# Decoder layers mixing RWKV, gated linear attention and paged softmax attention

A Trainium2 kernel in Tile, and a series of changes to it. Each change is traced through the code, then its result is given.

For each layer, DMAs on the sync queue stream weight tiles into a three-slot staging tag; ScalarE and VectorE split each tile into a high and a low part, and TensorE sums three products per 128 by 128 block in PSUM. The mixers `rwkv`, `gla` and `moba` are Python generators that `bg.step()` advances between the halves of each projection, so their instructions are interleaved with the projections. Their PSUM tiles come from the tags `"br"` with two slots and `"bg"` with four, beside the two banks of `pmm`. In `rwkv` the 16 by 16 diagonal blocks pass through the DRAM tile `md`, so that each partition inverts one block, and through `td` on the way back. The framework tracks the accesses to every tile and generates the waits between engines and DMAs.

## The inputs

The reference program's inputs, by name, type and shape:

~~~text
x_prompt: float32 [1, 256, 1024]
x_sample: float32 [8, 1, 1024]
cache_k: float32 [2, 20, 128, 8, 64]
cache_v: float32 [2, 20, 128, 8, 64]
page_table: int32 [8, 2]
state_gla: float32 [2, 8, 4, 64, 128]
state_wkv: float32 [2, 8, 8, 64, 64]
state_shift: float32 [2, 8, 1792]
w_in: float32 [2, 1024, 7952]
b_gate: float32 [2, 3, 1024]
gla_gk_up: float32 [2, 16, 256]
gla_gk_bias: float32 [2, 256]
gla_norm_w: float32 [2, 128]
rwkv_mu: float32 [2, 1792]
rwkv_w0: float32 [2, 512]
rwkv_w_up: float32 [2, 64, 512]
rwkv_a0: float32 [2, 512]
rwkv_a_up: float32 [2, 64, 512]
rwkv_g_up: float32 [2, 128, 512]
rwkv_k_k: float32 [2, 512]
rwkv_k_a: float32 [2, 512]
rwkv_r_k: float32 [2, 8, 64]
rwkv_ln_w: float32 [2, 512]
rwkv_ln_b: float32 [2, 512]
w_branch: float32 [2, 3, 512, 1024]
w_out: float32 [2, 1024, 1024]
ln1_g: float32 [2, 1024]
ln1_b: float32 [2, 1024]
w_up: float32 [2, 1024, 4096]
w_down: float32 [2, 4096, 1024]
ln2_g: float32 [2, 1024]
ln2_b: float32 [2, 1024]
~~~

## The kernel

This version passes the check below. Parts that the changes do not touch are left out, as marked.

~~~python
import math
from contextlib import ExitStack
import numpy as np
import concourse.bass as bass
import concourse.tile as tile
from concourse import mybir
from concourse._compat import with_exitstack
F32 = mybir.dt.float32
F32R = mybir.dt.float32r
I32 = mybir.dt.int32
AF = mybir.ActivationFunctionType
OP = mybir.AluOpType
AX = mybir.AxisListType
ALL = slice(None)
PSUM = bass.MemoryType.PSUM
D = 1024
T = 256
NS = 8
N = T + NS
W = 512
FF = 4096
PROJ = 1792
KT = D // 128
PAGE = 128
KAPPA = 0.606531
SPLITS = (256, 256, 512, 16, 512, 512, 512, 512, PROJ, 3 * D)
NCHUNK = 146
NBIG = {"f": 12, "r": 9}
HH = "rrrrfffg"
NT1 = {"f": 8, "r": 5, "g": 7}
NT2 = {"f": 3, "r": 6, "g": 13}
NBK = {"r": 2, "g": 4}
OWN = {"rwkv": "r", "samples": "r", "gla": "g", "moba": "g"}
NST = 3
NWP = 6
ND = 11
YK = 2
PRM = {}
# ... lines 39 to 43 left out
NPRM = _o
MERGE = (0, 2, 1)
CST = {}
# ... lines 47 to 52 left out
NCST = _o
NCA = CST["i16"][0]
def host_consts():
    c = np.zeros((128, NCST), np.float32)
    def put(name, a):
        o, w = CST[name]
        c[:, o:o + w] = a
# ... lines 60 to 91 left out
def host_spread():
    p = np.arange(128)
    e32 = (p[:, None] % 8 == 0) & (p[:, None] % 32 // 16 == p[None, :] // 64)
    e1 = (p[:, None] % 32 % 24 % 16 % 8 == 0) & (p[:, None] % 32 < 16) & (p[None, :] >= 0)
    return np.concatenate([e32, e1], 1).astype(np.float32)
@with_exitstack
def kernel_body(ctx: ExitStack, tc: tile.TileContext, i, o, depth):
    nc = tc.nc
    V, A, G, PE, SP = nc.vector, nc.scalar, nc.gpsimd, nc.tensor, nc.sync
    cpool = ctx.enter_context(tc.tile_pool(name="cpool", bufs=1))
    lpool = ctx.enter_context(tc.tile_pool(name="lpool", bufs=1))
    wst = ctx.enter_context(tc.tile_pool(name="wst", bufs=NST))
    wsp = ctx.enter_context(tc.tile_pool(name="wsp", bufs=NWP))
    big = ctx.enter_context(tc.tile_pool(name="big", bufs=1))
    dr = ctx.enter_context(tc.tile_pool(name="dr", bufs=1, space=bass.MemoryType.DRAM))
    sm = ctx.enter_context(tc.tile_pool(name="sm", bufs=1))
    t1 = ctx.enter_context(tc.tile_pool(name="t1", bufs=1))
    t2 = ctx.enter_context(tc.tile_pool(name="t2", bufs=1))
    pmm = ctx.enter_context(tc.tile_pool(name="pmm", bufs=2, space=PSUM))
    pbk = ctx.enter_context(tc.tile_pool(name="pbk", bufs=1, space=PSUM))
    who = ["f"]
    alpha = (2 * depth) ** 0.25
    HALF = [slice(0, 64), slice(64, 128)]
    def T1(shape, name, dt=F32):
        return t1.tile(shape, dt, tag="t" + who[0], name=name, bufs=NT1[who[0]])
    def T2(shape, name, dt=F32):
        return t2.tile(shape, dt, tag="t" + who[0], name=name, bufs=NT2[who[0]])
    def slot(shape, name, dt=F32):
        w = "r" if who[0] == "r" else "f"
        return big.tile(shape, dt, tag="s" + w, name=name, bufs=NBIG[w])
    class Rows:
        def __init__(self, n, name, dt=F32, width=N):
            self.t = [None] * (n // 4)
            self.new = name, dt, width, who[0]
        def part(self, e):
            if self.t[e] is None:
                name, dt, width, w = self.new
                was, who[0] = who[0], w
                self.t[e] = slot([128, 4, width], name, dt)
                who[0] = was
            return self.t[e]
        def __getitem__(self, at):
            return self.part(at[1] // 4)[at[0], at[1] % 4]
        def f32(self, k):
            return self.t[k // 4][:, k % 4].bitcast(F32)
    class Pairs:
        def __init__(self, n, name, dt):
            self.t = [T2([128, 2, N], name, dt) for _ in range(n // 2)]
        def __getitem__(self, at):
            return self.t[at[1] // 2][at[0], at[1] % 2]
    def bank(shape, name):
        w = who[0] if NBK.get(who[0]) else "g"
        return pbk.tile(shape, F32, tag="b" + w, name=name, bufs=NBK[w])
    def mm(out, l, r, start=True, stop=True):
        PE.matmul(out, l, r, start=start, stop=stop)
    def group(out, l, r, start, stop):
        PE.matmul(out, l, r, start=start, stop=stop, skip_group_check=True)
    def quad(products):
        out, l, r, start, stop = products[-1]
        head = PE.matmul(out, l, r, start=start, stop=stop).ins
        with tc.issue_after(head):
            for out, l, r, start, stop in products[:-1]:
                mm(out, l, r, start, stop)
    def narrow(out, src, sel):
        for m in range(4):
            for c in range(4):
                q = 32 * c
                mm(out(m, slice(q, q + 32)), src[:, 128 * m + q:128 * m + q + 32], sel)
    def split(src, hi, lo):
        A.copy(hi, src)
        V.tensor_sub(lo, src, hi.bitcast(F32))
    class Weights:
        def __init__(self):
            self.loaded = self.cut = self.used = 0
            self.st, self.pc = {}, {}
            self.total = depth * NCHUNK
        def load_to(self, c):
            while self.loaded <= min(c, self.total - 1):
                c_ = self.loaded
                t = wst.tile([128, 8, 128], F32, tag="st", name="st")
                SP.dma_start(t, i["w"][c_ // NCHUNK, c_ % NCHUNK])
                self.st[c_] = t
                self.loaded += 1
        def cut_to(self, c):
            while self.cut <= min(c, self.total - 1):
                c_ = self.cut
                self.load_to(c_)
                t = self.st.pop(c_)
                out = []
                for e in range(2):
                    wh = wsp.tile([128, 4, 128], F32R, tag="wh", name="wh")
                    wl = wsp.tile([128, 4, 128], F32R, tag="wl", name="wl")
                    split(t[:, 4 * e:4 * e + 4], wh, wl)
                    out.append((wh, wl))
                self.pc[c_] = out
                self.cut += 1
        def next(self):
            c = self.used
            self.used += 1
            ahead = NWP // 2 - 1
            self.cut_to(c + ahead)
            self.load_to(c + ahead + NST)
            return self.pc.pop(c)
    weights = Weights()
    def rest(n):
        for _ in range(n):
            yield
    class Bg:
        def __init__(self):
            self.gens = []
        def add(self, g):
            self.gens.append(g)
        def run(self, g):
            if g is not None:
                self.gens.insert(0, g)
        def step(self):
            for g in list(self.gens):
                who[0] = OWN.get(g.__name__, "f")
                end = next(g, "end") == "end"
                who[0] = "f"
                if end:
                    self.gens.remove(g)
        def drain(self):
            while self.gens:
                self.step()
        def finish(self, g):
            while g in self.gens:
                self.step()
    bg = Bg()
    def part(ps, w, base, rh, rl, k0, nk, first=True, last=True):
        for k in range(nk):
            wh, wl = w[(base + k) // 4]
            a, b = wh[:, (base + k) % 4], wl[:, (base + k) % 4]
            mm(ps, a, rh[ALL, k0 + k], first and k == 0, False)
            mm(ps, a, rl[ALL, k0 + k], False, False)
            mm(ps, b, rh[ALL, k0 + k], False, last and k == nk - 1)
    def unit(emit, x):
# ... lines 229 to 235 left out
        else:
            ps = pmm.tile([128, N], F32, tag="mm", name="ps")
        part(ps, w, 0, rh, rl, 0, 4, True, False)
        bg.step()
        part(ps, w, 4, rh, rl, 4, 4, False, True)
        if norm:
            x.early -= 1
            wgb = sm.tile([128, 2], F32, tag="wgb", name="wgb", bufs=4)
# ... lines 244 to 248 left out
    def evac(dst, ps, bias):
        if bias is None:
            A.copy(dst, ps)
        else:
            A.activation(dst, ps, AF.Identity, bias=bias)
    class Trunk:
        def __init__(self, h, l, norm=None, early=0):
            self.h, self.l, self.norm, self.early = h, l, norm, early
        def operand(self):
            if self.early:
                return self.norm.ch, self.norm.cl
            if self.norm is not None and self.h is None:
                bg.finish(self.norm.gen)
                self.h, self.l = self.norm.xh, self.norm.xl
            return self.h, self.l
    cst = cpool.tile([128, NCST], F32, name="cst")
    def C(name, lo=0, hi=None, p0=0, p1=128):
        b, w = CST[name]
        return cst[p0:p1, b + lo:b + (w if hi is None else hi)]
    ident = C("ident")
    ones = cpool.tile([128, 128], F32, name="ones")
    V.memset(ones, 1.0)
    x0, xh, xl = Rows(KT, "x0"), Rows(KT, "xh", F32R), Rows(KT, "xl", F32R)
    w0 = wst.tile([128, 8, 128], F32, tag="st", name="st")
    weights.st[0], weights.loaded = w0, 1
    def first(k, n):
        SP.dma_start(w0[:, k:k + n], i["w"][0, 0, :, k:k + n])
    def feat(k, n):
        SP.dma_start(x0.part(k // 4)[:, k % 4:k % 4 + n], i["xt"][:, k:k + n])
# ... lines 278 to 287 left out
    for e in range(2):
        wh, wl = wsp.tile([128, 4, 128], F32R, tag="wh", name="wh"), wsp.tile([128, 4, 128], F32R, tag="wl", name="wl")
# ... lines 290 to 298 left out
    ones7 = cpool.tile([128, 128], F32R, name="ones7")
    A.mul(ones7, ones, 1.0 / 128)
    onesd = cpool.tile([128, 128], F32, name="onesd")
    V.memset(onesd, 1.0 / D)
    eps = cpool.tile([128, 3], F32, name="eps")
    for n_, e_ in enumerate((1e-5, 1e-12, 64e-5)):
        V.memset(eps[:, n_:n_ + 1], e_)
    pt_i = cpool.tile([128, 16], I32, name="pt_i")
    G.dma_start(pt_i, i["page_table"].partition_broadcast(128))
    iot = cpool.tile([128, 1], I32, name="iot")
    G.iota(iot, pattern=[[0, 1]], base=0, channel_multiplier=1)
    idx = []
    def make_idx():
        pt_f = cpool.tile([128, 16], F32, name="pt_f")
        V.tensor_copy(pt_f, pt_i)
        io_f = cpool.tile([128, 1], F32, name="io_f")
        V.tensor_copy(io_f, iot)
        rows = i["kcache"].shape[0] // depth
        for l in range(depth):
            f = cpool.tile([128, 16], F32, name=f"idxf{l}")
# ... lines 319 to 321 left out
            t = cpool.tile([128, 16], I32, name=f"idx{l}")
# ... lines 323 to 338 left out
        def prepare(self, m):
            s = self.s[ALL, m]
            if isinstance(self.x, Rows):
                A.mul(s, s, alpha)
            else:
                A.mul(s, self.x.h.f32(m), alpha)
                V.scalar_tensor_tensor(s, self.x.l.f32(m), alpha, s, op0=OP.mult, op1=OP.add)
            if m > 2:
                G.tensor_tensor(s, s, self.k, op=OP.subtract)
        def add(self, m, ps):
            s = self.s[ALL, m]
            V.tensor_tensor(s, s, ps, op=OP.add)
            if m == 0:
                bg.add(self.shift())
            else:
                if m <= 2:
                    G.tensor_tensor(s, s, self.k, op=OP.subtract)
                self.take(m)
# ... lines 357 to 374 left out
        def sums(self, s=None, sq=None):
            last = s is not None
            p1 = self.p1 = bank([128, N], "lnm")
            p2 = self.p2 = bank([128, N], "lnv")
            mm(p1, onesd, self.a1, True, not last)
            mm(p2, onesd, self.a2, True, not last)
            if last:
                mm(p1, onesd, s, False, True)
                mm(p2, onesd, sq, False, True)
        def shift(self):
            yield
            pk = bank([128, N], "pk")
            sh = T1([128, N], "sh", F32R)
            A.copy(sh, self.s[ALL, 0])
            mm(pk, ones7, sh)
            self.k = T1([128, N], "kb")
            A.copy(self.k, pk)
            s = self.s[ALL, 0]
            G.tensor_tensor(s, s, self.k, op=OP.subtract)
            self.take(0)
        def fix(self, ps, wg, emit):
            u = T1([128, N], "u")
            V.scalar_tensor_tensor(u, self.mu, wg, ps[:, 0:N], op0=OP.mult, op1=OP.add)
            yield
            G.tensor_tensor(u, u, self.rs, op=OP.mult)
            yield
            yield from emit(u) or ()
        def finish(self):
            self.gen = self.normalise()
            bg.add(self.gen)
            if self.mode == "last":
                bg.finish(self.gen)
# ... lines 407 to 440 left out
            def sub(e, k):
                s = self.s[ALL, k]
                e.tensor_tensor(s, s, mu, op=OP.subtract)
# ... lines 444 to 462 left out
    for l in range(depth):
        prm = lpool.tile([128, NPRM], F32, tag="prm", name="prm", bufs=2)
        SP.dma_start(prm, i["prm"][l])
        def P(name, j=0, n=1, prm=prm):
            b = PRM[name] + j
            return prm[:, b:b + n]
        gup = lpool.tile([128, W], F32, tag="gup", name="gup")
        gku = lpool.tile([32, 256], F32, tag="gku", name="gku")
        shift0 = lpool.tile([128, 14, NS], F32, tag="shift0", name="shift0")
        half = lpool.tile([128, 32], F32, tag="half", name="half")
        ka1 = lpool.tile([128, 4], F32, tag="ka1", name="ka1")
# ... lines 474 to 484 left out
        if l == 0:
# ... lines 486 to 489 left out
            for k, n_ in enumerate(("e32", "e1")):
                selr[n_] = cpool.tile([128, 128], F32R, name="r" + n_)
                A.copy(selr[n_], sel_f[:, 128 * k:128 * k + 128])
            bonesr = cpool.tile([128, 128], F32R, name="bonesr")
# ... lines 494 to 503 left out
        if True:
            def halves(src, name):
                n = src.shape[1]
                hi = sm.tile([128, n, NS], F32R, tag=name + "h", name=name + "h")
                lo = sm.tile([128, n, NS], F32, tag=name + "l", name=name + "l")
                split(src, hi, lo)
                return hi.bitcast(F32), lo
            def parts(src, name):
                hi, lo = slot([128, 4, N], name + "h", F32R), slot([128, 4, N], name + "l", F32R)
                A.copy(hi, src)
                G.tensor_tensor(lo, src, hi.bitcast(F32), op=OP.subtract)
                return hi, lo
            def heads(ps, hl, m):
                mm(ps, bonesr, hl[0][:, m], True, False)
                mm(ps, bonesr, hl[1][:, m], False, True)
# ... lines 519 to 530 left out
            def spread(rs, sel, m):
                ps = bank([128, N], "sp")
                f = slice(32 * m, 32 * m + 32)
                mm(ps, selr[sel][f], rs[f])
                return ps
            def tok_rows(src, n, name):
                ps = bank([NS, n, 128], name)
                for m in range(n):
                    PE.transpose(ps[:, m], src[:, m, T:N], ident)
                return ps
            prp, pst = [None] * 4, [None] * 4
            sho = sm.tile([128, 14, 9], F32, tag="sho", name="sho")
            y_rwkv = [None]
            def tok_shift(g):
                n = 4 if g < 3 else 2
                pr = prp[g]
                d = slot([128, n, N], f"pst{g}")
                pst[g] = d
                G.tensor_sub(d[:, :, 0:T], pr[:, :, 0:T], pr[:, :, 1:T + 1])
                G.tensor_sub(d[:, :, T:N], shift0[:, 4 * g:4 * g + n, :], pr[:, :, T + 1:N + 1])
                for j in range(n):
                    V.scalar_tensor_tensor(d[:, j], d[:, j], P("mu", 4 * g + j), pr[:, j, 1:N + 1], op0=OP.mult, op1=OP.add)
                G.tensor_copy(sho[:, 4 * g:4 * g + n, :], pr[:, :, T:N + 1])
            def rwkv():
# ... lines 555 to 593 left out
                wS = sm.tile([128, 4, NS], F32, tag="wS", name="wS")
# ... lines 595 to 600 left out
                PC = sm.tile([128, 4, 4], F32, tag="PC", name="PC")
# ... lines 602 to 629 left out
                for hf in range(2):
                    hs = slice(2 * hf, 2 * hf + 2)
                    bt = slot([128, 2, 4, 128], f"bk{hf}")
                    qt = slot([128, 2, 4, 128], f"qr{hf}")
                    def v4(t):
                        return t[:, hs, 0:T].rearrange("p m (c t) -> p m c t", c=4)
# ... lines 636 to 644 left out
                for cc in range(2):
                    ps = bank([128, 2, 4, 64], "m")
                    for e in range(2):
                        for p in range(4):
                            for h2 in range(2):
                                f = HALF[h2]
                                c = 2 * cc + e
                                mm(ps[f, e, p], qr[p // 2][f, p % 2, c, 0:64], bk[p // 2][f, p % 2, c, 0:64])
                    V.tensor_tensor(Mt[:, 2 * cc:2 * cc + 2], ps, C("low")[:, None, None, :].to_broadcast([128, 2, 4, 64]), op=OP.mult)
                    yield
                Dg = T1([128, 4, 4, 16], "Dg")
                V.tensor_scalar(Dg, Mt[:, :, :, 0:16], C("rm", 0, 1), None, op0=OP.mult)
                for k in range(1, 4):
                    V.scalar_tensor_tensor(Dg, Mt[:, :, :, 16 * k:16 * k + 16], C("rm", k, k + 1), Dg, op0=OP.mult, op1=OP.add)
                md = dr.tile([8, 16, 16, 16], F32, tag="md", name="md")
                SP.dma_start(md.rearrange("b i q j -> (b i) (q j)"), Dg.rearrange("r c p j -> r (c p j)"))
                Mb = T1([128, 16, 16], "Mb")
                for b in range(8):
                    SP.dma_start(Mb[16 * b:16 * b + 16], md[b].rearrange("i q j -> q i j"))
                rk = slot([128, 4, N], "rk")
                for m in range(4):
                    V.scalar_tensor_tensor(rk[:, m], r7[:, m], P("r_k", m), k7[:, m], op0=OP.mult, op1=OP.mult)
                rks = parts(rk, "rk")
                while pst[2] is None:
                    yield
                v7 = pst[2]
                yield
                bon = slot([128, 4, N], "bon")
                for m in range(4):
                    ps = bank([128, N], "bo")
                    heads(ps, rks, m)
                    V.tensor_tensor(bon[:, m], ps, v7[:, m], op=OP.mult)
                yield
                ysm = sm.tile([128, 4, NS], F32, tag="ysm", name="ysm")
                over = []
                def samples():
                    KB = sm.tile([128, 4, 4, NS], F32, tag="KB", name="KB")
                    G.memset(KB, 0.0)
                    kb = sm.tile([128, 4, 4, NS], F32, tag="kb", name="kb")
                    G.memset(kb, 0.0)
                    rb = sm.tile([128, 4, 4, NS], F32, tag="rb", name="rb")
                    G.memset(rb, 0.0)
                    for h2 in range(2):
                        f = HALF[h2]
                        G.tensor_scalar(KB[f, :, h2], b7[f, :, T:N], -1.0, None, op0=OP.mult)
                        G.tensor_copy(KB[f, :, 2 + h2], k7[f, :, T:N])
# ... lines 691 to 695 left out
                    for h2 in range(2):
                        A.copy(Vr[32 * h2:32 * h2 + NS], vT[:, :, HALF[h2]])
                    def four(t):
                        return t.rearrange("f p g b -> f p (g b)")
# ... lines 700 to 710 left out
                    for hf in range(2):
                        t = slot([128, 2, NS, 64], "S0")
                        SP.dma_start(t, i["wkv0"][l, :, 2 * hf:2 * hf + 2])
                        S0.append(t)
                    yield from rest(4)
                    ps = bank([128, NS, 64], "sa")
                    quad([(ps[32 * p:32 * p + 32], C("selv"), Vr[:, p, None, :].to_broadcast([128, NS, 64]), True, False)
                          for p in range(4)])
                    quad([(ps[32 * p:32 * p + 32], four(kb)[:, p], S0[p // 2][:, p % 2], False, True) for p in range(4)])
                    Rr = T2([128, NS, 64], "Rr")
                    V.tensor_tensor(Rr, ps, C("d8")[:, :, None].to_broadcast([128, NS, 64]), op=OP.mult)
# ... lines 722 to 724 left out
                    for p in range(4):
                        if p % 2 == 0:
                            t = slot([128, 2, NS, 64], "R3", F32R)
                        R3.append(t[:, p % 2])
                        for u, r in enumerate((Rh, Rh, Rl, Rl)):
                            SP.dma_start(R3[p][32 * u:32 * u + 32].bitcast(F32), r[32 * p:32 * p + 32].bitcast(F32))
                    for p in range(4):
                        t = S0[p // 2][:, p % 2]
# ... lines 733 to 741 left out
                    ps = bank([128, NS, 64], "ysr")
                    quad([(ps[32 * p:32 * p + 32], four(rb)[:, p], S0[p // 2][:, p % 2], True, True) for p in range(4)])
                    for hf in range(2):
                        SP.dma_start(o["wkvs"][l, :, 2 * hf:2 * hf + 2], S0[hf])
                    Yr = T2([128, NS, 64], "Yr")
                    V.tensor_tensor(Yr, ps, C("d8")[:, :, None].to_broadcast([128, NS, 64]), op=OP.mult)
# ... lines 748 to 750 left out
                    for bl in range(2):
                        for h2 in range(2):
                            V.tensor_copy(ysm[HALF[h2], :, bl:NS:2], ps[HALF[bl], :, :, h2].rearrange("f q p -> f p q"))
                    yield
                    over.append(True)
                bg.add(samples())
                yield from rest(4)
                Tb = T2([128, 2, 16, 16], "Tb")
                G.tensor_copy(Tb[:, 0], C("i16").rearrange("q (i j) -> q i j", i=16))
                yield
                for j in range(15):
                    tmp = T1([128, 15 - j, j + 1], "tmp")
                    V.tensor_tensor(tmp, Mb[:, j + 1:16, j:j + 1].to_broadcast([128, 15 - j, j + 1]),
                                    Tb[:, 0, j:j + 1, 0:j + 1].to_broadcast([128, 15 - j, j + 1]), op=OP.mult)
                    V.tensor_tensor(Tb[:, 0, j + 1:16, 0:j + 1], Tb[:, 0, j + 1:16, 0:j + 1], tmp, op=OP.subtract)
                    if j == 7:
                        yield
                V.tensor_copy(Tb[:, 1], Tb[:, 0].rearrange("q i j -> q j i"))
                td = dr.tile([8, 16, 2, 16, 16], F32, tag="td", name="td")
                SP.dma_start(td.rearrange("b q z i j -> (b q) (z i j)"), Tb.rearrange("q z i j -> q (z i j)"))
                TZ = T2([128, 2, 16, 16], "TZ")
                for b in range(8):
                    for z in range(2):
                        SP.dma_start(TZ[16 * b:16 * b + 16, z], td[b, :, z].rearrange("q i j -> i q j"))
                yield
                yield from rest(15)
                yield from rest(5)
                Tt = slot([128, 4, 4, 64], "Tt")
                Zt = slot([128, 4, 4, 64], "Zt")
                for k in range(4):
                    for z, t in ((0, Tt), (1, Zt)):
                        (V.tensor_scalar if z else G.tensor_scalar)(
                            t[:, :, :, 16 * k:16 * k + 16], TZ[:, z].rearrange("r (c p) j -> r c p j", c=4), C("rm", k, k + 1), None, op0=OP.mult)
                yield
                Yt = slot([128, 4, 4, 64], "Yt")
                for cc in range(2):
# ... lines 787 to 792 left out
                for cc in range(2):
                    psz = bank([128, 2, 4, 64], "zy")
                    for c, p, b in all16[16 * cc:16 * cc + 16]:
                        mm(psz[b:b + 64, c % 2, p], Tt[b:b + 64, c, p], Yt[b:b + 64, c, p])
                    cs = slice(2 * cc, 2 * cc + 2)
                    V.tensor_tensor(Zt[:, cs], Zt[:, cs], psz, op=OP.subtract)
                    yield
# ... lines 800 to 823 left out
                def pairs(ps, over_rows, over_heads):
                    for p in range(4):
                        for h2 in range(2):
                            l, r = over_rows(p, h2)
                            group(ps[HALF[h2], p], l, r, p == 0, p == 3 and over_heads is None)
                    if over_heads is not None:
                        for p in range(4):
                            for h2 in range(2):
                                l, r = over_heads(p, h2)
                                group(ps[HALF[h2], p], l, r, False, p == 3)
                def pre_chunk(c):
                    MN = slot([128, 4, 2, 128], "MN")
                    psm = [bank([128, 4, 128], "mn") for _ in range(2)]
                    quad([(psm[h2][f, p], bk[p // 2][HALF[h2], p % 2, c, f], qr[p // 2][HALF[h2], p % 2, c], True, True)
                          for p in range(4) for f in HALF for h2 in range(2)])
                    for h2 in range(2):
                        V.tensor_tensor(MN[:, :, h2], psm[h2], C("mn")[:, None, :].to_broadcast([128, 4, 128]), op=OP.mult)
                    if c % 2 == 0:
                        ps = bank([128, 4, 2, 64], "vt")
                        for p in range(4):
                            PE.transpose(ps[:, p].rearrange("s h v -> s (h v)"), v7[:, p, 64 * c:64 * c + 128], ident)
                        for e in range(2):
                            UVs[c + e] = T2([128, 4, 2, 64], "UV")
                            G.memset(UVs[c + e][0:64], 0.0)
                            A.copy(UVs[c + e][64:128], ps[HALF[e]])
                    UV = UVs[c]
                    bkc = T2([128, 4, 128], "bkc")
# ... lines 851 to 854 left out
                def pre_chunk2(c):
                    MN, UV, bkc = pre[c]
                    ps = bank([128, 4, 128], "bkt")
                    for p in range(4):
                        PE.transpose(ps[:, p], bkc[:, p], ident)
                    bkt = T2([128, 4, 128], "bkt")
                    A.copy(bkt, ps)
                    pre[c] = MN, UV, bkt
# ... lines 863 to 867 left out
                for c in range(4):
                    MN, UV, bkt = pre.pop(c)
                    ts = slice(64 * c, 64 * c + 64)
                    W1 = T1([128, 4, 64], "W1")
                    psw = bank([128, 4, 64], "w1")
                    pairs(psw, lambda p, h2: (MN[:, p, h2, 0:64], UV[:, p, h2]),
                          None if St is None else lambda p, h2: (qr[p // 2][HALF[h2], p % 2, c, 0:64], St[HALF[h2], p]))
                    A.mul(W1, psw, -1.0)
                    if St is not None:
# ... lines 877 to 882 left out
                    for p in range(4):
                        for h2 in range(2):
                            f = HALF[h2]
                            mm(psu[f, p], Zt[f, c, p], W1[f, p])
                    V.tensor_copy(UV[0:64, :, 0], psu[0:64])
# ... lines 888 to 893 left out
                    for p in range(4):
                        for h2 in range(2):
                            f = HALF[h2]
                            mm(psd[f, p], bkt[:, p, f], UV[:, p, h2])
                    Sn = T1([128, 4, 64], "St")
# ... lines 899 to 945 left out
                def emit(ps, bias, m=m, g=g):
                    evac(prp[g][:, m % 4, 1:N + 1], ps, bias)
                    left[g] -= 1
                    if left[g] == 0:
                        tok_shift(g)
                        if not any(left):
                            SP.dma_start(o["shift"][l], sho)
                unit(emit, x)
            gq = T2([128, 2, N], "gq")
            def proj(dst, n):
                for j in range(n):
                    unit(lambda ps, bias: evac(dst[:, j], ps, bias), x)
# ... lines 958 to 971 left out
            def gla():
# ... lines 973 to 1005 left out
                vtt = [T2([128, 512], "vtt") for _ in range(2)]
                for tt in range(2):
                    ps = bank([128, 4, 128], "vttp")
                    for h in range(4):
                        PE.transpose(ps[:, h], gv[:, h, tt * 128:(tt + 1) * 128], ident)
                    A.copy(vtt[tt], ps.rearrange("p h d -> p (h d)"))
                yield
                yield
                ktt = T2([128, 2, 256], "ktt")
                ps = bank([128, 2, 256], "kttp")
                for tt in range(2):
                    for m in range(2):
                        PE.transpose(ps[:, tt, m * 128:(m + 1) * 128], kt_[:, m, tt * 128:(tt + 1) * 128], ident)
                A.copy(ktt, ps)
                ks = T1([128, 2, 8, 16], "ks")
# ... lines 1021 to 1023 left out
                qb = sm.tile([128, 2, 4, NS], F32, tag="qb", name="qb")
# ... lines 1025 to 1027 left out
                for h2 in range(2):
                    f, at = HALF[h2], slice(8 * h2, 8 * h2 + 8)
                    G.tensor_copy(ks[f, :, 0:2, at], kh[f, :, None, :].to_broadcast([64, 2, 2, NS]))
                    G.tensor_copy(ks[f, :, 2, at], kl[f])
# ... lines 1032 to 1038 left out
                for hp in range(2):
                    PE.transpose(pt[:, hp], ks[:, hp].rearrange("f u c -> f (u c)"), ident)
                    PE.transpose(pt[:, 2 + hp], vs[:, hp].rearrange("f u c -> f (u c)"), ident)
                A.copy(Lg, pt[:, 0:2])
                V.tensor_copy(Vg, pt[:, 2:4])
                yield
                At = [T2([128, 4, 128], f"At{tt}") for tt in range(2)]
                for tt in range(2):
                    G.memset(At[tt], 0.0)
                psa = [bank([128, 2, 2, 128], "gA") for _ in range(2)]
                quad([(psa[h2][HALF[a], tt, m], ki[HALF[h2], m, tt * 128 + 64 * a:tt * 128 + 64 * a + 64],
                       qd[HALF[h2], m, tt * 128:(tt + 1) * 128], True, True)
                      for tt in range(2) for m in range(2) for a in range(2) for h2 in range(2)])
                for h2 in range(2):
                    for tt in range(2):
                        V.copy_predicated(At[tt][:, h2:4:2], C("gla").bitcast(I32)[:, None, :].to_broadcast([128, 2, 128]), psa[h2][:, tt])
                yield
                Sg = [None]
                for c in range(4):
                    tt, rows = c // 2, HALF[c % 2]
                    psd = bank([128, 2, 128], "gds")
                    for h in range(4):
                        mm(psd[HALF[h % 2], h // 2], ktt[rows, tt, h * 64:(h + 1) * 64], vtt[tt][rows, h * 128:(h + 1) * 128])
                    Sn = T1([128, 2, 128], "Sg")
                    for m in range(2):
# ... lines 1064 to 1069 left out
                    if c % 2:
                        yield
                SP.dma_start(o["glap"][l], Sg[4])
                os_ = gv
                po = [bank([128, 2, 2, 128], "go") for _ in range(2)]
                for h2 in range(2):
                    for tt in range(2):
                        for m in range(2):
                            h = 2 * m + h2
                            group(po[h2][:, m, tt], vtt[tt][:, h * 128:(h + 1) * 128], At[tt][:, h], tt + m == 0, False)
                yield
                for c in range(1, 4):
                    for m in range(2):
                        for v in HALF:
                            for h2 in range(2):
                                f = HALF[h2]
                                group(po[h2][v, m, c // 2, 64 * (c % 2):64 * (c % 2) + 64], Sg[c][f, m, v], qd[f, m, 64 * c:64 * c + 64],
                                      False, c == 3 and m == 1)
# ... lines 1088 to 1091 left out
                for hp in range(2):
                    for q in range(2):
                        bs = slice(4 * q, 4 * q + 4)
                        S0 = T2([128, 4, 128], "gS0")
                        SP.dma_start(S0, i["gla0"][l, :, hp, bs])
                        Rg = T2([128, 4, 128], "Rg", F32R)
                        G.tensor_tensor(Rg, Vg[:, hp, None, :].to_broadcast([128, 4, 128]),
# ... lines 1099 to 1103 left out
                        V.tensor_tensor(S0, S0, ps, op=OP.add)
                        SP.dma_start(o["glas"][l, :, hp, bs], S0)
                        Ss.append(S0)
                        yield
                        yield
                ps = bank([128, 4, 128], "gos")
                quad([(ps[32 * n:32 * n + 32], qb[:, n // 2].rearrange("p g b -> p (g b)"), Ss[n], True, True) for n in range(4)])
                Yg = T2([128, 4, 128], "Yg")
                V.tensor_tensor(Yg, ps, C("g4")[:, :, None].to_broadcast([128, 4, 128]), op=OP.mult)
# ... lines 1113 to 1140 left out
                def emit_go(ps, bias):
                    s = T1([128, N], "sig")
                    A.activation(s, ps, AF.Tanh, scale=0.5)
                    V.tensor_scalar(s, s, 0.5, 0.5, op0=OP.mult, op1=OP.add)
                    V.tensor_tensor(go[:, j], s, ps, op=OP.mult)
# ... lines 1146 to 1161 left out
            def proj_rope(t):
                for m in range(4):
                    unit(lambda ps, bias, m=m: rope(t, m, ps), x)
            def gather4(src, n):
                out = []
                for c in range(4):
                    t = T2([128, 512], src)
                    k = 2 * (4 * (n // 2) + c) + n % 2
                    G.indirect_dma_start(out=t, out_offset=None, in_=i[src],
                                         in_offset=bass.IndirectOffsetOnAxis(ap=idx[l][:, k:k + 1], axis=0))
                    out.append(t)
                return out
            def moba():
# ... lines 1175 to 1208 left out
                gs = sm.tile([128, 2, 4], F32, tag="gs", name="gs")
# ... lines 1210 to 1215 left out
                for e in range(2):
# ... lines 1217 to 1226 left out
                    V.tensor_scalar(gs[:, e, 0:1], gs[:, e, 0:1], 0.0, 0.0, op0=OP.mult, op1=OP.is_equal)
                    V.copy_predicated(sc[:, e, 0:256], gs[:, e, 0:1].bitcast(I32).to_broadcast([128, 256]), pss)
                V.tensor_reduce(gs[:, :, 1], sc, axis=AX.X, op=OP.max)
                V.tensor_scalar(gs[:, :, 1], gs[:, :, 1], -0.125, None, op0=OP.mult)
# ... lines 1231 to 1240 left out
                for e in range(2):
                    for g in range(2):
                        PE.transpose(ps[:, e, g], sc[:, e, g * 128:(g + 1) * 128], ident)
                spt = T2([128, 2, 2, 128], "spt")
                A.copy(spt, ps)
                pow_ = bank([128, 2, 4, 32], "pow")
                mm(pow_, ones, dg)
                for h2 in range(2):
                    f = HALF[h2]
                    V.tensor_tensor(om[f, :, T:N].rearrange("p m b -> p b m"), pow_[f].rearrange("p e c j -> p (e c) j")[:, :, h2:8:2],
                                    mv[f, :, T:N].rearrange("p m b -> p b m"), op=OP.mult)
# ... lines 1252 to 1254 left out
                for e in range(2):
                    pov = bank([128, NS, 64], "pov")
                    for g in range(2):
                        quad([(pov[32 * c:32 * c + 32], spt[:, e, g, 32 * c:32 * c + 32], vc[c], g == 0, g == 1) for c in range(4)])
                        if e + g < 2:
                            vc = gather4("vcache", 2 * e + g + 1)
# ... lines 1261 to 1269 left out
                def pv(m, ex):
                    for h2 in range(2):
                        ps = bank([128, 3, 128], "pT")
                        for q in range(3):
                            PE.transpose(ps[:, q], ex[h2][:, q * 128:(q + 1) * 128], ident)
                        pT = T2([128, 3, 128], "pT")
                        A.copy(pT, ps)
                        ex[h2] = pT
                    yield
                    po = bank([128, T], "po")
                    vf = [slice(m * 128 + 64 * h2, m * 128 + 64 * h2 + 64) for h2 in range(2)]
                    quad([(po[HALF[h2]], vtm[0][:, vf[h2]], ex[h2][:, 0:2].rearrange("p a b -> p (a b)"), True, False) for h2 in range(2)])
                    quad([(po[HALF[h2], 128:256], vtm[1][:, vf[h2]], ex[h2][:, 2], False, True) for h2 in range(2)])
                    A.copy(om[:, m, 0:T], po)
                    yield
                for m in range(4):
                    ex = []
                    pss = [bank([128, 384], "qkT") for _ in range(2)]
                    for a in range(4):
                        keys = slice(0, 128) if a < 2 else slice(0, 256)
                        cols = slice(0, 128) if a < 2 else slice(128, 384)
                        for h2 in range(2):
                            f = HALF[h2]
                            mm(pss[h2][HALF[a % 2], cols], mq[f, m, 64 * a:64 * a + 64], mk[f, m, keys])
                    for h2 in range(2):
                        ps = pss[h2]
                        mx = sm.tile([128, 2], F32, tag="mx", name="mx", bufs=3)
                        sums = sm.tile([128, 2], F32, tag="sums", name="sums", bufs=3)
                        e_ = T2([128, 384], "e_")
                        V.tensor_tensor(e_[:, 0:128], ps[:, 0:128], C("causal"), op=OP.add)
                        A.copy(e_[:, 128:256], ps[:, 128:256])
                        V.tensor_tensor(e_[:, 256:384], ps[:, 256:384], C("causal"), op=OP.add)
                        V.tensor_reduce(mx[:, 0:1], e_[:, 0:128], axis=AX.X, op=OP.max)
                        V.tensor_reduce(mx[:, 1:2], e_[:, 128:384], axis=AX.X, op=OP.max)
                        V.tensor_scalar(mx, mx, -0.125, None, op0=OP.mult)
                        for tt, sl in ((0, slice(0, 128)), (1, slice(128, 384))):
                            A.activation(e_[:, sl], e_[:, sl], AF.Exp, bias=mx[:, tt:tt + 1], scale=0.125, accum_out=sums[:, tt:tt + 1])
                        V.reciprocal(sums, sums)
                        for tt, sl in ((0, slice(0, 128)), (1, slice(128, 384))):
                            V.tensor_scalar(e_[:, sl], e_[:, sl], sums[:, tt:tt + 1], None, op0=OP.mult)
                        ex.append(e_)
                        yield
                    yield from pv(m, ex)
            moba_ready = []
            mq = slot([128, 4, N], "mq")
            proj_rope(mq)
            moba_gen = moba()
            bg.add(moba_gen)
            mk = slot([128, 4, N], "mk")
            proj_rope(mk)
            mv = slot([128, 4, N], "mv")
            proj(mv, 4)
            moba_ready.append("mv")
            acc = Rows(KT, "acc")
            for n_ in MERGE:
                gen = (gla_gen, moba_gen, rwkv_gen)[n_]
                yh = None
                for q in range(2):
# ... lines 1328 to 1330 left out
                        def emit(ps, bias):
                            gt = T1([128, N], "gt")
                            A.activation(gt, ps, AF.Tanh, bias=half[:, 8 + n_ * 8 + m:9 + n_ * 8 + m], scale=0.5)
                            gts.append(gt)
                        unit(emit, x)
                    if yh is None:
                        bg.finish(gen)
                        yf = (gv, mq, y_rwkv[0])[n_]
                        yh = Rows(4, "yh", F32R)
                        yl = Rows(4, "yl", F32R)
                        for m in range(4):
                            split(yf[:, m], yh[ALL, m], yl[ALL, m])
                    for e in range(4):
# ... lines 1344 to 1346 left out
                        ps = pmm.tile([128, N], F32, tag="mm", name="psb")
# ... lines 1348 to 1354 left out
        if True:
# ... lines 1356 to 1374 left out
                def emit_h(ps, bias, h=hh[m // 4][ALL, m % 4], lo=hl[m // 4][ALL, m % 4]):
                    r = T1([128, N], "hr")
                    A.activation(r, ps, AF.Relu, bias=bias)
                    yield
                    G.tensor_tensor(r, r, r, op=OP.mult)
                    yield
                    split(r, h, lo)
# ... lines 1382 to 1384 left out
            for m in range(KT):
                ps = pmm.tile([128, N], F32, tag="mm", name="psd")
# ... lines 1387 to 1395 left out
def _layout(v):
    L = v["w_in"].shape[0]
# ... lines 1398 to 1403 left out
    def tiles(w):
        k, m = w.shape
        return w.reshape(k // 128, 128, m // 128, 128).transpose(2, 0, 1, 3)
    ws = []
    for l in range(L):
        win = v["w_in"][l]
        def cols(n, c):
            return tiles(win[:, o_[n]:o_[n] + c])
        pr = cols("pr", PROJ)
# ... lines 1413 to 1448 left out
def kernel(**inputs):
# ... lines 1450 to 1452 left out
    L = v["w_in"].shape[0]
# ... lines 1454 to 1456 left out
    for n, a in lay.items():
        arrays[f"in_{n}"] = a
        ins[n] = nc.dram_tensor(f"in_{n}", a.shape, mybir.dt.from_np(a.dtype), kind="ExternalInput").ap()
    for n, s in (("y", (128, KT, N)), ("k", (L, 128, 4, N)), ("v", (L, 128, 4, N)), ("glap", (L, 128, 2, 128)),
                 ("glas", (L, 128, 2, NS, 128)), ("wkvp", (L, 128, 4, 64)), ("wkvs", (L, 128, 4, NS, 64)), ("shift", (L, 128, 14, 9))):
        outs[n] = nc.dram_tensor(f"out_{n}", s, F32, kind="ExternalOutput").ap()
# ... lines 1463 to 1479 left out
~~~

## The check

Each version is built for the chip and then run in the instruction-level simulator with its race detector on. The run must end, and the outputs must be finite and agree with the reference within bounds. A version can fail by a data race (a PSUM bank conflict among them), a semaphore race, a deadlock, NaN or inf, wrong values, a read of memory that it has not written, or a refusal by the build. The simulator fills memory that was never written with NaN and refuses most reads of bytes that still belong to an earlier tile. Tile gives a tile its slot at its first write; tiles of one tag take their slots in the order in which the code first writes them, while other ready work may be reordered; a deadlock over slots is found when the kernel is built.

## Change 1, to the kernel above

~~~diff
--- before.py
+++ after.py
@@ -146,11 +146,14 @@
         PE.matmul(out, l, r, start=start, stop=stop)
     def group(out, l, r, start, stop):
         PE.matmul(out, l, r, start=start, stop=stop, skip_group_check=True)
-    def quad(products):
-        out, l, r, start, stop = products[-1]
+    def quad(products, heads=1):
+        out, l, r, start, stop = products[-heads]
         head = PE.matmul(out, l, r, start=start, stop=stop).ins
+        for out, l, r, start, stop in products[len(products) - heads + 1:]:
+            with tc.issue_after(head):
+                head = PE.matmul(out, l, r, start=start, stop=stop).ins
         with tc.issue_after(head):
-            for out, l, r, start, stop in products[:-1]:
+            for out, l, r, start, stop in products[:-heads]:
                 mm(out, l, r, start, stop)
     def narrow(out, src, sel):
         for m in range(4):
@@ -190,7 +193,7 @@
             self.used += 1
             ahead = NWP // 2 - 1
             self.cut_to(c + ahead)
-            self.load_to(c + ahead + NST)
+            self.load_to(c + ahead + NST - 1)
             return self.pc.pop(c)
     weights = Weights()
     def rest(n):
@@ -656,11 +659,10 @@
                 V.tensor_scalar(Dg, Mt[:, :, :, 0:16], C("rm", 0, 1), None, op0=OP.mult)
                 for k in range(1, 4):
                     V.scalar_tensor_tensor(Dg, Mt[:, :, :, 16 * k:16 * k + 16], C("rm", k, k + 1), Dg, op0=OP.mult, op1=OP.add)
-                md = dr.tile([8, 16, 16, 16], F32, tag="md", name="md")
-                SP.dma_start(md.rearrange("b i q j -> (b i) (q j)"), Dg.rearrange("r c p j -> r (c p j)"))
+                md = dr.tile([16, 8, 16, 16], F32, tag="md", name="md")
+                SP.dma_start(md.rearrange("q b i j -> (b i) q j"), Dg.rearrange("r c p j -> r (c p) j"))
                 Mb = T1([128, 16, 16], "Mb")
-                for b in range(8):
-                    SP.dma_start(Mb[16 * b:16 * b + 16], md[b].rearrange("i q j -> q i j"))
+                SP.dma_start(Mb, md.rearrange("q b i j -> (q b) i j"))
                 rk = slot([128, 4, N], "rk")
                 for m in range(4):
                     V.scalar_tensor_tensor(rk[:, m], r7[:, m], P("r_k", m), k7[:, m], op0=OP.mult, op1=OP.mult)
@@ -766,12 +768,11 @@
                     if j == 7:
                         yield
                 V.tensor_copy(Tb[:, 1], Tb[:, 0].rearrange("q i j -> q j i"))
-                td = dr.tile([8, 16, 2, 16, 16], F32, tag="td", name="td")
-                SP.dma_start(td.rearrange("b q z i j -> (b q) (z i j)"), Tb.rearrange("q z i j -> q (z i j)"))
+                td = dr.tile([2, 16, 8, 16, 16], F32, tag="td", name="td")
+                SP.dma_start(td.rearrange("z q b i j -> (q b) z (i j)"), Tb.rearrange("q z i j -> q z (i j)"))
                 TZ = T2([128, 2, 16, 16], "TZ")
-                for b in range(8):
-                    for z in range(2):
-                        SP.dma_start(TZ[16 * b:16 * b + 16, z], td[b, :, z].rearrange("q i j -> i q j"))
+                for z in range(2):
+                    SP.dma_start(TZ[:, z], td[z].rearrange("q b i j -> (b i) q j"))
                 yield
                 yield from rest(15)
                 yield from rest(5)
@@ -835,7 +836,7 @@
                     MN = slot([128, 4, 2, 128], "MN")
                     psm = [bank([128, 4, 128], "mn") for _ in range(2)]
                     quad([(psm[h2][f, p], bk[p // 2][HALF[h2], p % 2, c, f], qr[p // 2][HALF[h2], p % 2, c], True, True)
-                          for p in range(4) for f in HALF for h2 in range(2)])
+                          for p in range(4) for f in HALF for h2 in range(2)], 2)
                     for h2 in range(2):
                         V.tensor_tensor(MN[:, :, h2], psm[h2], C("mn")[:, None, :].to_broadcast([128, 4, 128]), op=OP.mult)
                     if c % 2 == 0:
@@ -1048,7 +1049,7 @@
                 psa = [bank([128, 2, 2, 128], "gA") for _ in range(2)]
                 quad([(psa[h2][HALF[a], tt, m], ki[HALF[h2], m, tt * 128 + 64 * a:tt * 128 + 64 * a + 64],
                        qd[HALF[h2], m, tt * 128:(tt + 1) * 128], True, True)
-                      for tt in range(2) for m in range(2) for a in range(2) for h2 in range(2)])
+                      for tt in range(2) for m in range(2) for a in range(2) for h2 in range(2)], 2)
                 for h2 in range(2):
                     for tt in range(2):
                         V.copy_predicated(At[tt][:, h2:4:2], C("gla").bitcast(I32)[:, None, :].to_broadcast([128, 2, 128]), psa[h2][:, tt])
@@ -1285,12 +1286,9 @@
                 for m in range(4):
                     ex = []
                     pss = [bank([128, 384], "qkT") for _ in range(2)]
-                    for a in range(4):
-                        keys = slice(0, 128) if a < 2 else slice(0, 256)
-                        cols = slice(0, 128) if a < 2 else slice(128, 384)
-                        for h2 in range(2):
-                            f = HALF[h2]
-                            mm(pss[h2][HALF[a % 2], cols], mq[f, m, 64 * a:64 * a + 64], mk[f, m, keys])
+                    part_ = ((slice(0, 128), slice(0, 128)), (slice(128, 384), slice(0, 256)))
+                    quad([(pss[h2][HALF[a], cols], mq[HALF[h2], m, 128 * b + 64 * a:128 * b + 64 * a + 64], mk[HALF[h2], m, keys], True, True)
+                          for b, (cols, keys) in enumerate(part_) for a in range(2) for h2 in range(2)], 2)
                     for h2 in range(2):
                         ps = pss[h2]
                         mx = sm.tile([128, 2], F32, tag="mx", name="mx", bufs=3)
~~~

The change lets `quad` lead with several products, uses that for `psm`, `psa` and `pss`, shortens the weight prefetch by one tile, and rearranges `md` and `td` so that fewer DMAs fill `Mb` and `TZ`. Two things are to be checked: whether `Mb` and `Tb` keep one partition order from `md` to `TZ`, and whether `quad` with two heads issues each product exactly once.

`Dg` has rows r = 16b + i and sixteen column blocks q = 4c + p. The store through `md.rearrange("q b i j -> (b i) q j")` puts block (b, q) at `md[q, b]`, and the load names its rows `(q b)`, so partition 8q + b of `Mb` holds that block. The loop over `j` works inside each partition, so `Tb` keeps 8q + b. The store into `td` names `(q b)`, and the load puts `(b i)` on the partitions of `TZ` with q behind it. Each block returns to rows 16b to 16b + 15 at column block q. Each load waits for its store, because accesses to `md` and `td` are tracked.

For n products with two heads, `quad` issues `products[-2]`, then the slice from n - 1, which is the last, then the n - 2 of `products[:-heads]`: n in all, none twice. With one head the middle slice is empty. The two heads have `h2` 0 and 1, so they open the two banks. Every product of these three calls carries `True, True` for its own region, so order changes no sum. The shorter prefetch leaves at most two uncut tiles in the three staging slots instead of three, and `cut_to` still calls `load_to(c_)` before it takes a tile.

Verdict: it passes the check.

Result: the version passed the check.

## Change 2, on top of change 1

~~~diff
--- before.py
+++ after.py
@@ -1286,9 +1286,12 @@
                 for m in range(4):
                     ex = []
                     pss = [bank([128, 384], "qkT") for _ in range(2)]
-                    part_ = ((slice(0, 128), slice(0, 128)), (slice(128, 384), slice(0, 256)))
-                    quad([(pss[h2][HALF[a], cols], mq[HALF[h2], m, 128 * b + 64 * a:128 * b + 64 * a + 64], mk[HALF[h2], m, keys], True, True)
-                          for b, (cols, keys) in enumerate(part_) for a in range(2) for h2 in range(2)], 2)
+                    for a in range(4):
+                        keys = slice(0, 128) if a < 2 else slice(0, 256)
+                        cols = slice(0, 128) if a < 2 else slice(128, 384)
+                        for h2 in range(2):
+                            f = HALF[h2]
+                            mm(pss[h2][HALF[a % 2], cols], mq[f, m, 64 * a:64 * a + 64], mk[f, m, keys])
                     for h2 in range(2):
                         ps = pss[h2]
                         mx = sm.tile([128, 2], F32, tag="mx", name="mx", bufs=3)
~~~

The change issues the products that fill `pss` in `moba` as plain `mm` calls in a loop over `a`, in place of one `quad` with two heads. Two things are to be checked: whether each `mm` pairs the same `mq` and `mk` slices with the same region of `pss`, and whether both `pss` banks stay ordered against their other users without `issue_after`.

The loop makes eight products. `mq[f, m, 64 * a:64 * a + 64]` starts at query 0, 64, 128 or 192 and writes `HALF[a % 2]`; `a < 2` uses keys 0 to 127 and columns 0 to 127, the rest keys 0 to 255 and columns 128 to 383. In the version it starts from, `128 * b + 64 * a` gives the same four offsets with the same keys and columns. In both, `h2` picks the bank and the 64 partitions of both operands. The regions are disjoint and fill 128 by 384 of each tile. `start` defaults to True, and the Trainium skill's PSUM page says this clears written bits, not data, so finished regions survive.

At `a` = 0 the first writes open `pss[0]` and then `pss[1]`, in tag `"bg"` with four slots. Each first write waits for the release of the slot's earlier tile, which depends on all that tile's accessors. The reads by `V.tensor_tensor` and `A.copy` wait for the products they need. `issue_after` added only an unsynchronised edge on TensorE, so dropping it removes no wait between engines.

Verdict: it passes the check.

Result: the version passed the check.

## Change 3, on top of change 1

~~~diff
--- before.py
+++ after.py
@@ -1049,7 +1049,7 @@
                 psa = [bank([128, 2, 2, 128], "gA") for _ in range(2)]
                 quad([(psa[h2][HALF[a], tt, m], ki[HALF[h2], m, tt * 128 + 64 * a:tt * 128 + 64 * a + 64],
                        qd[HALF[h2], m, tt * 128:(tt + 1) * 128], True, True)
-                      for tt in range(2) for m in range(2) for a in range(2) for h2 in range(2)], 2)
+                      for tt in range(2) for m in range(2) for a in range(2) for h2 in range(2)])
                 for h2 in range(2):
                     for tt in range(2):
                         V.copy_predicated(At[tt][:, h2:4:2], C("gla").bitcast(I32)[:, None, :].to_broadcast([128, 2, 128]), psa[h2][:, tt])
~~~

The change calls `quad` for the `psa` products in `gla` with its default of one head instead of two. Two things are to be checked: whether the products into `psa[0]` wait for the earlier user of that bank when only a `psa[1]` product leads, and whether both `psa` tiles can take their slots in the resulting order of first writes.

With one head, `products[-1]` is issued first: `tt`, `m`, `a` and `h2` all 1, into `psa[1]`. Fifteen products follow, beginning with all four at 0, into `psa[0]`. The edge from `issue_after` concerns only the order on TensorE and carries no wait for a reader. The first product into `psa[0]` is that tile's first write, so it takes its own slot and itself waits for the release of the slot's earlier tile, a release that depends on every accessor of that tile. Nothing relies on the head having waited for this bank.

`gla` uses tag `"bg"` with four slots. The first writes are `psa[1]` and then `psa[0]`, with no other first write between them. Neither tile feeds the other, and `V.copy_predicated` reads both only after all sixteen products in the code, so neither slot is needed back to grant the other. Each tile gets eight disjoint regions of 64 partitions by 128 columns, which fill it. Every product has `True, True`, so none adds to another and the order leaves the values alone.

Verdict: it passes the check.

Result: the version passed the check.

## Change 4, on top of change 1

~~~diff
--- before.py
+++ after.py
@@ -659,10 +659,11 @@
                 V.tensor_scalar(Dg, Mt[:, :, :, 0:16], C("rm", 0, 1), None, op0=OP.mult)
                 for k in range(1, 4):
                     V.scalar_tensor_tensor(Dg, Mt[:, :, :, 16 * k:16 * k + 16], C("rm", k, k + 1), Dg, op0=OP.mult, op1=OP.add)
-                md = dr.tile([16, 8, 16, 16], F32, tag="md", name="md")
-                SP.dma_start(md.rearrange("q b i j -> (b i) q j"), Dg.rearrange("r c p j -> r (c p) j"))
+                md = dr.tile([8, 16, 16, 16], F32, tag="md", name="md")
+                SP.dma_start(md.rearrange("b i q j -> (b i) (q j)"), Dg.rearrange("r c p j -> r (c p j)"))
                 Mb = T1([128, 16, 16], "Mb")
-                SP.dma_start(Mb, md.rearrange("q b i j -> (q b) i j"))
+                for b in range(8):
+                    SP.dma_start(Mb[16 * b:16 * b + 16], md[b].rearrange("i q j -> q i j"))
                 rk = slot([128, 4, N], "rk")
                 for m in range(4):
                     V.scalar_tensor_tensor(rk[:, m], r7[:, m], P("r_k", m), k7[:, m], op0=OP.mult, op1=OP.mult)
~~~

The change gives `md` the shape `[8, 16, 16, 16]`, stores `Dg` into it with matching rows, and fills `Mb` by eight DMAs of 16 partitions instead of one. Two things are to be checked: whether the eight loads fill every partition of `Mb` with one whole block of `Dg`, and whether the partition order of `Mb` matches the one that `td` and `TZ` assume for `Tb`.

The store writes `Dg` row 16b + i to `md[b, i]`, with q = 4c + p in the next dimension. Load b copies `md[b]` as `i q j -> q i j` into partitions 16b to 16b + 15. Eight loads of 16 partitions cover all 128, and partition 16b + q receives the 256 elements of block (b, q). Each partition of `Mb` holds one whole block.

The loop over `j` combines `Mb` and `Tb` within a partition, so `Tb` also has block (b, q) at 16b + q. The store into `td` names its rows `"z q b i j -> (q b) z (i j)"`, which reads a partition as 8q' + b'. Partition 16b + q therefore lands at q' = 2b + q // 8 and b' = q % 8. Partition 1 holds block (0, 1), but goes to `td[z, 0, 1]`, and the load into `TZ` places it in rows 16 to 31 at column block 0 instead of rows 0 to 15 at column block 1. Only partitions 0 and 127 keep their places. `Tt` and `Zt` take finite inverses that belong to other blocks.

Verdict: it gives wrong values.

Result: the version gave wrong values.

~~~text
output 0 (1, 256, 1024): relative error 3.793e-02 (under 2e-2 is asked for); farthest at (0, 127, 877): -1.7230145931243896 for -1.9757757186889648
output 1 (8, 1, 1024): relative error 4.192e-06 (under 2e-2 is asked for); farthest at (6, 0, 71): -0.47811394929885864 for -0.47813132405281067
output 2 (2, 1, 256, 8, 64): relative error 1.144e-02 (under 2e-2 is asked for); farthest at (1, 0, 27, 6, 3): -0.9821321964263916 for -0.8326714038848877
output 3 (2, 1, 256, 8, 64): relative error 1.132e-02 (under 2e-2 is asked for); farthest at (1, 0, 27, 3, 63): 0.22231659293174744 for 0.38593244552612305
output 4 (2, 8, 1, 8, 64): relative error 3.246e-06 (under 2e-2 is asked for); farthest at (1, 2, 0, 6, 33): -1.1892911195755005 for -1.1892458200454712
[cut]
~~~

## Change 5, on top of change 1

~~~diff
--- before.py
+++ after.py
@@ -768,11 +768,12 @@
                     if j == 7:
                         yield
                 V.tensor_copy(Tb[:, 1], Tb[:, 0].rearrange("q i j -> q j i"))
-                td = dr.tile([2, 16, 8, 16, 16], F32, tag="td", name="td")
-                SP.dma_start(td.rearrange("z q b i j -> (q b) z (i j)"), Tb.rearrange("q z i j -> q z (i j)"))
+                td = dr.tile([8, 16, 2, 16, 16], F32, tag="td", name="td")
+                SP.dma_start(td.rearrange("b q z i j -> (b q) (z i j)"), Tb.rearrange("q z i j -> q (z i j)"))
                 TZ = T2([128, 2, 16, 16], "TZ")
-                for z in range(2):
-                    SP.dma_start(TZ[:, z], td[z].rearrange("q b i j -> (b i) q j"))
+                for b in range(8):
+                    for z in range(2):
+                        SP.dma_start(TZ[16 * b:16 * b + 16, z], td[b, :, z].rearrange("q i j -> i q j"))
                 yield
                 yield from rest(15)
                 yield from rest(5)
~~~

The change gives `td` the shape `[8, 16, 2, 16, 16]`, stores `Tb` into it with matching rows, and fills `TZ` by sixteen DMAs instead of two. Two things are to be checked: whether the `(b q)` order of the store into `td` is the partition order that `Tb` inherits from `Mb`, and whether the sixteen loads cover all of `TZ` before `Tt` and `Zt` read it.

`Mb` is filled by `SP.dma_start(Mb, md.rearrange("q b i j -> (q b) i j"))`, so partition 8q + b holds block (b, q) of `Dg`, and `Tb`, computed partition by partition, has the same order. The new store names its rows `"b q z i j -> (b q) (z i j)"`, which reads a partition as 16b' + q'. Partition 8q + b therefore goes to b' = q // 2 and q' = 8(q % 2) + b. Partition 1 holds block (1, 0), but is stored at `td[0, 1]`. Only partitions 0 and 127 agree in both orders, so 126 blocks are stored under another block's indices.

The loads run over eight `b` and two `z`, each filling 16 partitions with 16 by 16 elements. Together they cover 128 partitions and both planes of `TZ`, and the tracked accesses make `Tt` and `Zt` wait for them. Coverage holds, but the loads trust the indices of `td`: the inverse of block (1, 0) arrives in rows 0 to 15 at column block 1, where rows 16 to 31 at column block 0 should have had it. The products with `Tt` and `Zt` then use inverses of other blocks.

Verdict: it gives wrong values.

Result: the version gave wrong values.

~~~text
output 0 (1, 256, 1024): relative error 3.841e-02 (under 2e-2 is asked for); farthest at (0, 220, 701): -0.024850156158208847 for -0.2759241759777069
output 1 (8, 1, 1024): relative error 4.192e-06 (under 2e-2 is asked for); farthest at (6, 0, 71): -0.47811394929885864 for -0.47813132405281067
output 2 (2, 1, 256, 8, 64): relative error 1.157e-02 (under 2e-2 is asked for); farthest at (1, 0, 27, 6, 3): -0.99628746509552 for -0.8326714038848877
output 3 (2, 1, 256, 8, 64): relative error 1.147e-02 (under 2e-2 is asked for); farthest at (1, 0, 27, 0, 9): -1.1026771068572998 for -1.2364352941513062
output 4 (2, 8, 1, 8, 64): relative error 3.246e-06 (under 2e-2 is asked for); farthest at (1, 2, 0, 6, 33): -1.1892911195755005 for -1.1892458200454712
[cut]
~~~
